# A change to a kernel

A Trainium2 kernel in Tile. Each change is traced through the code before it is run; then its result is given, and at the end why.

## The inputs

From the reference program:

~~~python
D_MODEL = 1024
BATCH = 1
SEQ = 256
DEPTH = 2
GRID_W = 64
CTX_LEN = 256
NORM_EPS = 1e-6
NEG_INF = -1e30
SSD_D_INNER = 1024
SSD_HEAD_DIM = 64
SSD_HEADS = SSD_D_INNER // SSD_HEAD_DIM
SSD_GROUPS = 2
SSD_STATE = 128
SSD_CONV = 5
SSD_CHUNK = 128
SSD_XBC = SSD_D_INNER + 2 * SSD_GROUPS * SSD_STATE
NA_HEADS = 8
NA_HEAD_DIM = 64
NA_WIDTH = NA_HEADS * NA_HEAD_DIM
NA_WIN_ROWS = 8
NA_WIN_COLS = 16
NA_QCOLS = 16
NA_KCOLS = NA_QCOLS + NA_WIN_COLS
CONF_WIDTH = 512
CONF_KERNEL = 31
N_BRANCH = 3
D_FF = 2816
N_EXPERTS = 8
TOP_K = 2
D_FF_EXPERT = 2816
IN_WIDTHS = (SSD_D_INNER, SSD_XBC, SSD_HEADS, SSD_HEADS, NA_WIDTH, NA_WIDTH, NA_WIDTH, 2 * CONF_WIDTH, N_BRANCH * D_MODEL)
IN_COLS = sum(IN_WIDTHS)
kernel_name = 'hybrid_ssd_natten_conformer_moe_dit'
~~~

The reference program's inputs, by name, type and shape:

~~~text
x: float32 [1, 256, 1024]
c: float32 [1, 1024]
ctx: float32 [1, 256, 1024]
c_ctx: float32 [1024]
ada_w: float32 [2, 1024, 6144]
ada_b: float32 [2, 6144]
norm_mix: float32 [2, 1024]
norm_ffn: float32 [2, 1024]
w_in: float32 [2, 1024, 8224]
ssd_conv_w: float32 [2, 5, 1536]
ssd_conv_b: float32 [2, 1536]
ssd_a_log: float32 [2, 2, 16]
ssd_dt_bias: float32 [2, 2, 16]
ssd_d: float32 [2, 16]
ssd_norm: float32 [2, 1024]
ssd_out: float32 [2, 1024, 1024]
na_rpb: float32 [2, 8, 15, 31]
na_out: float32 [2, 512, 1024]
conf_conv_w: float32 [2, 31, 512]
conf_conv_b: float32 [2, 512]
conf_ln_g: float32 [2, 512]
conf_ln_b: float32 [2, 512]
conf_out: float32 [2, 512, 1024]
w_o: float32 [2, 1024, 1024]
ffn_gate: float32 [1, 1024, 2816]
ffn_up: float32 [1, 1024, 2816]
ffn_down: float32 [1, 2816, 1024]
moe_router: float32 [1, 1024, 8]
moe_gate: float32 [1, 8, 1024, 2816]
moe_up: float32 [1, 8, 1024, 2816]
moe_down: float32 [1, 8, 2816, 1024]
final_norm: float32 [1024]
~~~

## The kernel

This version passes the check below. Parts that the changes do not touch are left out, as marked.

~~~python
import math
from contextlib import ExitStack
from itertools import chain
import concourse.bass as bass
import concourse.tile as tile
from concourse import mybir
from concourse._compat import with_exitstack
F32 = mybir.dt.float32
F32R = mybir.dt.float32r
I32 = mybir.dt.int32
AF = mybir.ActivationFunctionType
ALU = mybir.AluOpType
AX = mybir.AxisListType
PSUM = bass.MemoryType.PSUM
D = 1024
KD = D // 128
DEPTH = 2
LC = 256
LL = 256
T = LC + LL
NB = T // 128
H = 16
G = 2
NH = 8
CONF = 512
CK = 31
FF = 2816
NE = 8
EPS = 1e-6
OFF = dict(z=0, xbc=2, q=5, k=6, v=7, glua=8, glug=9, gate=10)
_C = {}
# ... lines 32 to 36 left out
NCOL = _n
_K = {}
# ... lines 39 to 43 left out
NCON = _n
class Body:
    def __init__(self, ctx, tc, a, out, dbg=None, stop=None):
        self.ctx, self.tc, self.a, self.out = ctx, tc, a, out
        self.dbg, self.stop = dbg, stop
        self.nc = tc.nc
        self.bg = []
        ep = ctx.enter_context
        self.cst = ep(tc.tile_pool(name="cst", bufs=1))
        self.pacc = ep(tc.tile_pool(name="pacc", bufs=4, space=PSUM))
        self.pwk = ep(tc.tile_pool(name="pwk", bufs=4, space=PSUM))
    def pools(self, stack, phase, p8, p4, p2, raw, wh, **n2):
        self.n2 = n2
        ep = stack.enter_context
        tp = lambda n, b: ep(self.tc.tile_pool(name=n + phase, bufs=b))
        self.bufs = (raw, wh)
        self.stg, self.hp = tp("stg", 1), tp("hp", 1)
        self.p8, self.p4, self.p2, self.wk = tp("p8", p8), tp("p4", p4), tp("p2", p2), tp("wk", 1)
    def acc(self, name):
        return self.pacc.tile([128, 512], F32, name=name, tag="acc")
    def pw(self, name):
        return self.pwk.tile([128, 512], F32, name=name, tag="pw")
    def t8(self, name, dt=F32):
        return self.p8.tile([128, 1024], dt, name=name, tag="t8")
    def t8c(self, name, dt=F32):
        return self.cst.tile([128, 1024], dt, name=name, tag="t8c", bufs=6)
    def t4(self, name, dt=F32):
        return self.p4.tile([128, 1024], dt, name=name, tag="t4")
    def t2(self, name, dt=F32, tag="t2"):
        return self.p2.tile([128, 512], dt, name=name, tag=tag, bufs=self.n2.get(tag))
    def chunks(self, n, w, name, dt=F32, new=None):
        per = 1024 // w
        r = []
        for i in range(0, n, per):
            t = (new or self.t8)(f"{name}_{i}", dt)
            r += [t[:, j * w:(j + 1) * w] for j in range(min(per, n - i))]
        return r
    def pair(self, n, w, name, new=None):
        r = [], []
        for i in range(0, n, 1024 // w):
            for x, s in zip(r, "HL"):
                x += self.chunks(min(1024 // w, n - i), w, f"{name}{s}{i}", F32R, new if s == "L" else None)
        return r
    def split(self, src, Hd, Ld):
        nc = self.nc
        nc.scalar.activation(Hd, src, AF.Copy)
        nc.vector.tensor_tensor(Ld, src, Hd.bitcast(F32), op=ALU.subtract)
    def raw(self, src, name, tag="raw"):
        t = self.stg.tile([128, 1024], F32, name=name, tag=tag, bufs=self.bufs[0] if tag == "raw" else 1)
        self.nc.sync.dma_start(t, src)
        return t
    def weight(self, src, name, keep=None):
        t = self.raw(src, "r_" + name)
        if keep is not None:
            p = [(self.t8c if keep < 3 else self.t8)(s + name, F32R) for s in "hl"]
            self.split(t, *p)
            return p
        Hd = self.stg.tile([128, 1024], F32R, name="h_" + name, tag="wh", bufs=self.bufs[1])
        Ld = self.stg.tile([128, 1024], F32R, name="l_" + name, tag="wl", bufs=self.bufs[1])
        self.split(t, Hd, Ld)
        return Hd, Ld
    PR = dict(w=10000, ev=5000, conv=0, att=5000, ssd=5000, ada=5000, norm=20000, init=30000)
    def prio(self, what):
        n = self.PR[what]
        return self.tc.high_priority(offset=n) if n else ExitStack()
    def pump(self):
        for job in list(self.bg):
            job[2] += job[1]
            while job[2] > 0:
                try:
                    with self.prio(job[3]):
                        job[2] -= next(job[0])
                except StopIteration:
                    self.bg.remove(job)
                    break
    def spawn(self, gen, rate, what):
        job = [gen, rate, 0.0, what]
        self.bg.append(job)
        return job
    def drain(self, *jobs):
        for job in jobs:
            if job in self.bg:
                self.bg.remove(job)
                for _ in job[0]:
                    pass
    def wstat(self, wu, kc, cols, x, tok, evac, name, early=False):
        mm = self.nc.tensor.matmul
        def prods(o, out, w, i, nk, t0, t1, first):
            for k in range(nk):
                kk = i * nk + k
                wh, wl = (p[:, k, o * 128:(o + 1) * 128] for p in w)
                xh, xl = x[0][kk][:, t0:t1], x[1][kk][:, t0:t1]
                mm(out, wh, xh, start=(first and kk == 0), stop=False, skip_group_check=True)
                mm(out, wh, xl, start=False, stop=False, skip_group_check=True)
                mm(out, wl, xh, start=False, stop=(kk == kc - 1), skip_group_check=True)
# ... lines 139 to 173 left out
        def prods(j, x, out, w, i, nk):
            for k in range(nk):
                kk = i * nk + k
                xh, xl = x[0][kk], x[1][kk]
                mm(out, xh, w[0][:, k, :], start=(kk == 0), stop=False, skip_group_check=True)
                mm(out, xh, w[1][:, k, :], start=False, stop=False, skip_group_check=True)
                mm(out, xl, w[0][:, k, :], start=False, stop=(kk == kc - 1), skip_group_check=True)
# ... lines 181 to 207 left out
    def units(t, per, c0=0, i0=0):
        return lambda c, i: t[(c0 + c) * per + i0 + i]
    @staticmethod
    def tblocks(x, n, w=128):
        return [tuple([p[:, j * w:(j + 1) * w] for p in s] for s in x) for j in n]
    def col(self, name, i=None):
        a, b = _C[name]
        return self.cols[:, a:b] if i is None else self.cols[:, a + i:a + i + 1]
    def con(self, name):
        a, b = _K[name]
        return self.con_t[:, a:b]
    def setup(self):
        nc, a = self.nc, self.a
        self.colt = [self.cst.tile([128, NCOL], F32, name=f"cols{l}") for l in range(DEPTH)]
        nc.sync.dma_start(self.colt[0], a["cols"][0])
        self.nhalf = self.cst.tile([128, 1], F32, name="nhalf")
        nc.gpsimd.memset(self.nhalf, -0.5)
        self.cols = self.colt[0]
        sc = self.cst.tile([128, KD, 32], F32, name="sc")
        nc.gpsimd.memset(sc, 0.0)
        nc.scalar.activation(sc[:, :, 0:2], self.col("c").rearrange("p (s k) -> p k s", s=2), AF.Silu)
        self.sc = sc
        self.mod, self.mc = {}, {}
    def load_x(self, name):
        nc, a = self.nc, self.a
        q = nc.sync if name == "0" else nc.scalar
        t = self.xslot(f"Xl{name}")
        self.X = [self.t8(f"Xc{name}{i}") for i in range(2)] + [t[:, i * D:(i + 1) * D] for i in range(2)]
        for i in range(2):
            q.dma_start(self.X[i], a["ctx"][0, i * 128:(i + 1) * 128, :])
        q.dma_start(t.rearrange("p (b d) -> p b d", b=2), a["x"][0].rearrange("(b p) d -> p b d", p=128))
    def xslot(self, name, dt=F32):
        return self.cst.tile([128, 2048], dt, name=name, tag="xslot")
# ... lines 241 to 245 left out
        first = (l, g) == (0, 0)
# ... lines 247 to 263 left out
    def adas(self, l, gs):
        for g in gs:
            yield from self.ada(l, g)
            if g != 1:
                self.norms(l, g // 2)
    def norms(self, l, which):
        a, b = (((l, 0), 0), ((l, 0), 2)) if which == 0 else (((l, 1), 2), ((l, 2), 0))
        self.mc[l, which] = [self.mod_cols(self.mod[g], j0, f"{which}{n}{l}") for n, (g, j0) in (("s", a), ("c", b))]
    def mod_cols(self, m, j0, name):
        nc = self.nc
        ps = self.pw("mc" + name)
        for b in range(4):
            nc.tensor.transpose(ps[:, b * 128:(b + 1) * 128], m[:, b * 128:(b + 1) * 128], self.con("id"))
        t = self.cst.tile([128, 2, 4, 2], F32, name="mcs" + name, tag="mcs" + name[:2], bufs=1)
        nc.vector.tensor_copy(t, ps.rearrange("p (b j q) -> p j b q", b=4, j=4)[:, j0:j0 + 2, :, 0:2])
        return t.rearrange("p j b s -> p (j b) s")
    def mod_rows(self, m, j0, name, streams):
        nc = self.nc
        t = [self.t8(f"mr{name}{s}") for s in streams]
        sel = self.con("sel").rearrange("p (s j) -> p s j", s=2)
        for i, s in enumerate(streams):
            for j in range(2):
                ps = self.pw(f"mr{name}{s}{j}")
                nc.tensor.matmul(ps, sel[:, s, j0 + j:j0 + j + 1].to_broadcast([128, 128]), m, start=True, stop=True)
                nc.scalar.activation(t[i][:, j * 512:(j + 1) * 512], ps, AF.Copy)
        return dict(zip(streams, t))
    def xnorm(self, b, name, xn=None):
        nc = self.nc
        xn = self.t4("xn" + name) if xn is None else xn
        ss = self.wk.tile([128, 3], F32, name="ss" + name, tag="ss", bufs=2)
# ... lines 294 to 302 left out
    def affine(self, gcol, scale, name):
        nc = self.nc
        av = self.wk.tile([128, KD, 2], F32, name="av" + name, tag="av", bufs=2)
        nc.vector.scalar_tensor_tensor(av, scale, 1.0, gcol[:, :, None].to_broadcast([128, KD, 2]),
                                       op0=ALU.add, op1=ALU.mult)
        return av
    def hmod(self, gcol, shift, scale, name, order=range(NB)):
        nc = self.nc
        av = self.affine(gcol, scale, name)
        H_, L_ = ([self.hp.tile([128, 2048], F32R, name=f"h{s}{name}{i}", tag="h", bufs=4) for i in range(2)] for s in "HL")
# ... lines 313 to 332 left out
    def conv5(self, i, ps, u, name):
        nc = self.nc
        ns = ps.shape[1] // 256
        cvt = self.t2(f"cv{name}{i}", tag="ev")
        cv = cvt.rearrange("p (s t) -> p s t", t=256)[:, :ns]
        ut = u[i][:, T - ns * 256:T]
        with self.prio("w"):
            nc.scalar.activation(ut, ps, AF.Copy)
        x = ut.rearrange("p (s t) -> p s t", t=256)
        w = self.col("cw").rearrange("p (i k) -> p i k", k=5)
        self.taps(x, cv, w[:, i], self.col("cb", i), range(5))
        nc.scalar.activation(ut, cvt[:, :ns * 256], AF.Silu)
    def taps(self, x, y, w, bias, order):
        nc = self.nc
        n = w.shape[1]
        for k in sorted(order, key=lambda k: k != n // 2):
            s = k - n // 2
            if s == 0:
                nc.vector.tensor_scalar(y, x, w[:, k:k + 1], bias, op0=ALU.mult, op1=ALU.add)
                continue
            a, b = max(0, -s), 256 - max(0, s)
            nc.vector.scalar_tensor_tensor(y[:, :, a:b], x[:, :, a + s:b + s], w[:, k:k + 1], y[:, :, a:b], op0=ALU.mult, op1=ALU.add)
    def mix(self, l):
        nc = self.nc
        full = l == 0
        W = lambda name: self.units(self.a["w_in"][l], 4, OFF[name])
# ... lines 359 to 361 left out
        nm = f"L{l}"
# ... lines 363 to 371 left out
            def ev_g(o, ps):
                sg[o] = self.t2(f"sg{nm}{o}")
                nc.scalar.activation(sg[o][:, :nt], ps, AF.Sigmoid)
            def ev_a(o, ps):
                nc.vector.tensor_tensor(cu[o], ps, sg[o][:, :nt], op=ALU.mult)
# ... lines 377 to 380 left out
        def qkv():
            q = self.chunks(4, nt, "q" + nm)
            kT = self.chunks(4, T, "kT" + nm)
            v = self.chunks(NB, 512, "v" + nm)
            self.wstat(W("q"), KD, 512, h, tok, lambda o, ps: nc.scalar.activation(q[o], ps, AF.Copy, scale=0.125), "q" + nm)
            self.wstat(W("k"), KD, 512, h, (0, T), lambda o, ps: nc.scalar.activation(kT[o], ps, AF.Copy), "k" + nm)
            self.wmov(W("v"), KD, 512, self.tblocks(h, range(NB)), lambda i, c, ps: nc.scalar.activation(v[i], ps, AF.Copy), "v" + nm)
            r[1] = self.pair(4, nt, f"o{l}")
            jobs[1] = self.spawn(self.attention(l, q, kT, v, nt, r[1]), self.RATE["att"][l], "att")
        def xbc():
            u = self.u = self.chunks(12, T, "u" + nm, new=self.t8c)
            xtok = (0, T) if full else (lambda o: (0, T) if o < 10 else (LC, T))
            self.wstat(W("xbc"), KD, 1536, h, xtok, lambda o, ps: self.conv5(o, ps, u, nm), "xbc" + nm)
        def ssd():
            jobs[0] = self.spawn(self.ssd(l, nt), self.RATE["ssd"][l], "ssd")
        def z():
            zs = self.chunks(KD, nt, "z" + nm)
            self.wstat(W("z"), KD, D, h, tok, lambda o, ps: nc.scalar.activation(zs[o], ps, AF.Silu), "z" + nm)
            if jobs[0] not in self.bg:
                jobs[0] = self.spawn(iter(()), self.RATE["ssd"][l], "ssd")
            jobs[0][0] = chain(jobs[0][0], self.ssd_norm(l, zs, nt))
        def branch(b):
            self.drain(jobs[b])
            name, x, kc = ((("ssd_out", self.y_, 8) if b == 0 else ("na_out", r[1], 4)) if b < 2 else ("conf_out", self.c_, 4))
            if self.dump(("y", "att", "conf")[b], x):
                return True
            add = r.get("merged")
            self.project(l, gates[b], x, kc, self.units(a[name][l], kc // 2), nt, add, name)
            r.setdefault("merged", gates[b])
# ... lines 410 to 436 left out
    ORDER = ("glu dt qkv xbc g1 ssd p1 g2 p2 z g0 p0", "glu dt qkv xbc g1 ssd p1 g2 p2 z g0 p0")
    RATE = dict(conv=(2.0, 2.5), att=(5.0, 4.0), ssd=(7.0, 10.0), ada=(0.35, 0.6))
    def gate(self, l, br, tok):
        nt = tok[1] - tok[0]
        g = self.chunks(KD, nt, f"g{l}{br}")
        self.wstat(self.units(self.a["w_in"][l], 4, OFF["gate"] + 2 * br), KD, D, self.h, tok,
                   lambda o, ps: self.nc.scalar.activation(g[o], ps, AF.Sigmoid), f"wg{l}{br}")
        return g
    def project(self, l, g, x, kc, wu, nt, add, name):
        nc = self.nc
        def ev(o, ps):
            nc.vector.tensor_tensor(g[o], ps, g[o], op=ALU.mult)
            if add is not None:
                nc.vector.tensor_tensor(add[o], add[o], g[o], op=ALU.add)
        self.wstat(wu, kc, D, x, (0, nt), ev, f"wb{l}{name}")
    def dump(self, stop, p):
        if self.stop != stop:
            return False
        for n, x in zip("HL", p):
            for i, t in enumerate(x):
                self.nc.sync.dma_start(self.dbg[n][:, i, :], t.bitcast(F32))
        return True
    def out_res(self, wu, kc, x, blks, name, late=True):
        nc = self.nc
        t0 = min(blks)
        def ev(i, c, ps):
            cs = slice(c * 512, (c + 1) * 512)
            t = self.t2(f"or{name}{i}{c}", tag="ev")
            nc.vector.tensor_tensor(t, ps, self.mrow[blks[i] // 2][:, cs], op=ALU.mult)
            xs = self.X[blks[i]][:, cs]
            nc.vector.tensor_tensor(xs, xs, t, op=ALU.add)
        self.wmov(wu, kc, D, self.tblocks(x, [b - t0 for b in blks]), ev, name, late)
    def attention(self, l, q, kT, v, nt, o_):
        nc = self.nc
        streams = ([(0, 256, False)] if l == 0 else []) + [(nt - 256, 512, True)]
        for q0, nk, lat in streams:
            nkb = nk // 128
            for hp in range(4):
                po = self.pw(f"po{l}{q0}{hp}")
                for j in range(2):
# ... lines 477 to 479 left out
                    P = [self.t2(f"P{tag}{qb}") for qb in range(nk // 256)]
                    P = P if lat else [P[0][:, 0:256], P[0][:, 256:512]]
                    PT = self.t4("PT" + tag).rearrange("p (k t) -> p k t", t=256)
                    st = self.wk.tile([128, 2, 6], F32, name="st" + tag, tag="ast", bufs=2)
                    if lat:
                        bt = self.t2("bt" + tag).rearrange("p (b k) -> p b k", b=2)
                        nc.sync.dma_start(bt, self.a["bias"][l, hh])
                        for qb in range(2):
                            ps = self.pw(f"S{tag}{qb}")
                            nc.tensor.matmul(ps, qh[:, q0 + qb * 128:q0 + (qb + 1) * 128], kh, start=True, stop=True)
                            nc.vector.tensor_tensor(P[qb][:, 256:512], ps[:, 256:512], bt[:, qb, :], op=ALU.add)
                            nc.vector.tensor_reduce(st[:, qb, 0:1], ps[:, 0:256], axis=AX.X, op=ALU.max)
                            nc.vector.tensor_reduce(st[:, qb, 1:2], P[qb][:, 256:512], axis=AX.X, op=ALU.max)
                            nc.vector.tensor_scalar(st[:, qb, 2:3], st[:, qb, 0:1], st[:, qb, 1:2], -1.0, op0=ALU.max, op1=ALU.mult)
                            nc.scalar.activation(P[qb][:, 0:256], ps[:, 0:256], AF.Exp, bias=st[:, qb, 2:3], accum_out=st[:, qb, 3:4])
                            nc.scalar.activation(P[qb][:, 256:512], P[qb][:, 256:512], AF.Exp, bias=st[:, qb, 2:3], accum_out=st[:, qb, 4:5])
                        nc.vector.tensor_tensor(st[:, :, 5], st[:, :, 3], st[:, :, 4], op=ALU.add)
                    else:
                        ps = self.pw(f"S{tag}")
                        for qb in range(2):
                            nc.tensor.matmul(ps[:, qb * 256:(qb + 1) * 256], qh[:, q0 + qb * 128:q0 + (qb + 1) * 128],
                                             kh[:, 0:256], start=True, stop=True)
                        nc.vector.tensor_reduce(st[:, :, 2], ps.rearrange("p (b k) -> p b k", b=2), axis=AX.X, op=ALU.max, negate=True)
                        for qb in range(2):
                            nc.scalar.activation(P[qb], ps[:, qb * 256:(qb + 1) * 256], AF.Exp, bias=st[:, qb, 2:3], accum_out=st[:, qb, 5:6])
                    nc.vector.reciprocal(st[:, :, 5], st[:, :, 5])
                    for qb in range(2):
                        nc.vector.tensor_scalar(P[qb], P[qb], st[:, qb, 5:6], None, op0=ALU.mult)
                        pt = self.pw(f"PT{tag}{qb}")
                        for kb in range(nkb):
# ... lines 510 to 512 left out
                    for kb in range(nkb):
                        nc.tensor.matmul(po[64 * j:64 * j + 64, 0:256], v[kb][:, hh * 64:(hh + 1) * 64], PT[:, kb, :],
                                         start=(kb == 0), stop=(kb == nkb - 1), skip_group_check=True)
                    yield 3.6 if lat else 1.6
                self.split(po[:, 0:256], o_[0][hp][:, q0:q0 + 256], o_[1][hp][:, q0:q0 + 256])
    def conv31(self, cu, cv, nt):
        w = self.col("fw").rearrange("p (i k) -> p i k", k=CK)
        v = lambda t: t.rearrange("p (s t) -> p s t", t=256)
        order = sorted(range(CK), key=lambda k: k != CK // 2)
        for i in range(4):
            for k in order:
                self.taps(v(cu[i]), v(cv[i]), w[:, i], self.col("fb", i), (k,))
                yield 0.56 * nt / 512
    def conformer(self, l, cu, cv, nt):
        nc = self.nc
        yield from self.conv31(cu, cv, nt)
        ps = self.pw(f"lnm{l}")
        for i in range(4):
            nc.tensor.matmul(ps[:, :nt], self.con("ones"), cv[i], start=(i == 0), stop=(i == 3))
        pq = self.pw(f"rcln{l}")
        for i in range(4):
            nc.vector.scalar_tensor_tensor(cv[i], ps[:, :nt], -1.0 / CONF, cv[i], op0=ALU.mult, op1=ALU.add)
            sq = self.t2(f"lsq{l}{i}", tag="hm")[:, :nt]
            nc.scalar.activation(sq, cv[i], AF.Square)
            self.rowsum(pq, sq, nt, i, 4)
            yield 1.0
        r = self.rowrs(pq, nt, CONF, f"ln{l}")
        yield 2.0
        if l == 0:
            t = self.xslot("cL", F32R)
# ... lines 543 to 545 left out
        for i in range(4):
            nc.vector.tensor_tensor(cv[i], cv[i], r, op=ALU.mult)
            nc.scalar.activation(cv[i], cv[i], AF.Silu, bias=self.col("lb", i), scale=self.col("lg", i))
            self.split(cv[i], c_[0][i], c_[1][i])
            yield 1.0
    def rowsum(self, ps, sq, nt, i, n):
        for b in range(nt // 128):
            self.nc.tensor.matmul(ps[:, b:b + 1], sq[:, b * 128:(b + 1) * 128], self.con("ones")[:, 0:1],
                                  start=(i == 0 and b == 0), stop=(i == n - 1), skip_group_check=True)
    def rowrs(self, ps, nt, width, name):
        nc = self.nc
        nb = nt // 128
        r = self.wk.tile([128, NB], F32, name="rr" + name, tag="rr", bufs=2)[:, :nb]
        nc.vector.tensor_scalar(r, ps[:, :nb], 1.0 / width, EPS, op0=ALU.mult, op1=ALU.add)
        nc.gpsimd.tensor_tensor(r, r, self.nhalf.to_broadcast([128, nb]), op=ALU.pow)
        pr = self.pw("rb" + name)
        for b in range(nb):
            nc.tensor.transpose(pr[:, b * 128:(b + 1) * 128], r[:, b:b + 1].to_broadcast([128, 128]), self.con("id"))
        return pr[:, :nt]
    def dt_path(self, l):
        nc = self.nc
        nm = f"{l}"
        w = self.t2("wdt" + nm)[:, :KD * 32].rearrange("p (k n) -> p k n", k=KD)
        wH = self.t2("wdtH" + nm, F32R)[:, :KD * 32].rearrange("p (k n) -> p k n", k=KD)
        wL = self.t2("wdtL" + nm, F32R)[:, :KD * 32].rearrange("p (k n) -> p k n", k=KD)
        with self.prio("w"):
            nc.sync.dma_start(w, self.a["w_dt"][l])
            self.split(w, wH, wL)
        ps = self.acc("dt" + nm)
        for k in range(KD):
            nc.tensor.matmul(ps[0:32, :], wH[:, k, :], self.h[0][k], start=(k == 0), stop=False)
            nc.tensor.matmul(ps[0:32, :], wH[:, k, :], self.h[1][k], start=False, stop=False)
            nc.tensor.matmul(ps[0:32, :], wL[:, k, :], self.h[0][k], start=False, stop=(k == KD - 1))
        dT = self.t2("dT" + nm)
        nc.scalar.activation(dT[0:32, :], ps[0:32, :], AF.Copy)
        pt = self.pw("dtt" + nm)
        for b in range(NB):
            nc.tensor.transpose(pt[:, b * 32:(b + 1) * 32], dT[0:32, b * 128:(b + 1) * 128], self.con("id")[0:32, 0:32])
        n = NB * 32
        tmp = self.t2("dtt" + nm)
        x, e, zt, y = (tmp[:, i * n:(i + 1) * n] for i in range(4))
        b3 = lambda t: t.rearrange("p (b h) -> p b h", b=NB)
# ... lines 588 to 601 left out
        big = lambda s: self.wk.tile([128, NB, 2, H], F32, name=s + nm, tag=s, bufs=1)
# ... lines 603 to 605 left out
        ea = self.wk.tile([128, 32], F32, name="ea" + nm, tag="ea", bufs=1)
        nc.scalar.activation(ea, self.col("alog"), AF.Exp)
        dA = self.t2("dtA" + nm)[:, :n]
        nc.vector.scalar_tensor_tensor(b3(dA), b3(fl(dt)), -1.0, bc(ea), op0=ALU.mult, op1=ALU.mult)
        dA4 = dA.rearrange("p (b r h) -> p b r h", b=NB, r=2)
# ... lines 611 to 622 left out
    def xs_t(self, b, half, name):
        ps = self.pw(f"xt{name}{b}{half}")
        for i in range(4):
            self.nc.tensor.transpose(ps[:, i * 128:(i + 1) * 128], self.u[half * 4 + i][:, b * 128:(b + 1) * 128], self.con("id"))
        return ps
    def ssd(self, l, nt):
        nc = self.nc
        full = l == 0
        nm = f"S{l}"
# ... lines 632 to 634 left out
        def states(b, dirs):
            pb = self.pw(f"bt{nm}{b}")
            for g in range(G):
                nc.tensor.transpose(pb[:, g * 128:(g + 1) * 128], u[8 + g][:, b * 128:(b + 1) * 128], self.con("id"))
            Bp = self.t2(f"Bp{nm}{b}")[:, :256]
            nc.scalar.activation(Bp, pb[:, :256], AF.Copy)
            for g in range(G):
                px = self.xs_t(b, g, "s" + nm)
                for r in dirs:
                    xe = self.t2(f"xe{nm}{b}{r}{g}")
                    nc.vector.tensor_tensor(hd(xe), hd(px), hb(we, b, r, g), op=ALU.mult)
                    ps = self.pw(f"st{nm}{b}{r}{g}")
                    nc.tensor.matmul(ps, Bp[:, g * 128:(g + 1) * 128], xe, start=True, stop=True)
                    yield r, g, ps
        def step(dst, prev, b, r, g, ps):
            sl = slice(g * 512, (g + 1) * 512)
            if prev is None:
                nc.scalar.activation(dst[:, sl], ps, AF.Copy)
                return
            nc.vector.tensor_tensor(hd(dst[:, sl]), hd(prev[:, sl]), hb(cd, b, r, g), op=ALU.mult)
            nc.vector.tensor_tensor(dst[:, sl], dst[:, sl], ps, op=ALU.add)
        def hst(name):
            return self.t8(f"hs{nm}{name}0"), self.t8(f"hs{nm}{name}1")
        (f1, b0), (ff, fb) = hst("c"), hst("f")
        s0 = self.t4(f"s0{nm}")
        for r, g, ps in states(0, (0, 1)):
            step((f1, s0)[r], None, 0, r, g, ps)
            yield 0.8
        for r, g, ps in states(1, (0, 1)):
            if r == 0:
                step(ff, f1, 1, 0, g, ps)
            else:
                step(b0, None, 1, 1, g, ps)
                step(fb, b0, 0, 1, g, s0[:, g * 512:(g + 1) * 512])
            yield 1.8
        if full:
            yield from self.ssd_y(nm, 0, (None, b0))
            yield from self.ssd_y(nm, 1, (f1, None))
        lf1, lb0 = hst("l")
        for r, g, ps in states(2, (0,)):
            step(lf1, ff, 2, 0, g, ps)
            yield 1.8
        for r, g, ps in states(3, (1,)):
            step(lb0, fb, 3, 1, g, ps)
            yield 1.8
        yield from self.ssd_y(nm, 2, (ff, lb0))
        yield from self.ssd_y(nm, 3, (lf1, fb))
    def ssd_norm(self, l, zs, nt):
        nc, u, nm = self.nc, self.u, f"S{l}"
        t0 = T - nt
        pq = self.pw("rcy" + nm)
        for j in range(KD):
            y = u[j][:, t0:T]
            nc.vector.tensor_tensor(y, y, zs[j], op=ALU.mult)
            sq = self.t2(f"ysq{nm}{j}", tag="hm")[:, :nt]
            nc.scalar.activation(sq, y, AF.Square)
            self.rowsum(pq, sq, nt, j, KD)
            yield 1.0
        r = self.rowrs(pq, nt, D, "y" + nm)
        yield 2.0
        y_ = self.y_ = self.pair(KD, nt, "y" + nm, self.t8c)
        for j in range(KD):
            y = u[j][:, t0:T]
            nc.vector.scalar_tensor_tensor(y, y, self.col("sn", j), r, op0=ALU.mult, op1=ALU.mult)
            self.split(y, y_[0][j], y_[1][j])
            yield 1.0
    def ssd_y(self, nm, b, hin):
        nc = self.nc
# ... lines 703 to 705 left out
        ecs = self.wk.tile([128, 2, H], F32, name=f"ecs{nm}{b}", tag="ecs", bufs=2)
        nc.scalar.activation(ecs, cs[:, b], AF.Exp)
        psc = self.pw(f"sc{nm}{b}")
        for g in range(G):
            nc.tensor.matmul(psc[:, g * 128:(g + 1) * 128], u[8 + g][:, bs], u[10 + g][:, bs], start=True, stop=True)
        scm = self.t2(f"scm{nm}{b}").rearrange("p (r g l) -> p r g l", r=2, g=G)
        for r in range(2):
            msk = self.con("le" if r == 0 else "ge")
            nc.vector.tensor_tensor(scm[:, r], psc[:, :256].rearrange("p (g l) -> p g l", g=G),
                                    msk[:, None, :].to_broadcast([128, G, 128]), op=ALU.mult)
        for g in range(G):
            px = self.xs_t(b, g, "y" + nm)
            xd = {}
            for r in range(2):
                xd[r] = self.t2(f"xd{nm}{b}{g}{r}")
                nc.vector.tensor_tensor(hd(xd[r]), hd(px), dt[:, b, r, g * 8:(g + 1) * 8, None].to_broadcast([128, 8, 64]), op=ALU.mult)
            pd = self.pw(f"yd{nm}{b}{g}")
            for r in range(2):
                for hq in range(2):
# ... lines 725 to 728 left out
                    M = self.t2(f"M{nm}{b}{g}{r}{hq}").rearrange("p (h l) -> p h l", h=4)
# ... lines 730 to 733 left out
                    for i in range(4):
                        hl = hq * 4 + i
                        nc.tensor.matmul(pd[64 * (i % 2):64 * (i % 2) + 64, (hl // 2) * 128:(hl // 2 + 1) * 128],
                                         xd[r][:, hl * 64:(hl + 1) * 64], M[:, i, :],
                                         start=(r == 0 and hl < 2), stop=(r == 1 and hl > 5), skip_group_check=True)
                    yield 1.8
            prev = None
            for r in range(2):
                if hin[r] is None:
                    continue
                rep = self.t2(f"rep{nm}{b}{g}{r}")
                nc.scalar.activation(hd(rep), ecs[:, r, g * 8:(g + 1) * 8, None].to_broadcast([128, 8, 64]), AF.Copy)
                pe = self.pw(f"pe{nm}{b}{g}{r}")
# ... lines 747 to 751 left out
                E = self.t2(f"E{nm}{b}{g}{r}")
# ... lines 753 to 758 left out
            for i in range(4):
                y = u[g * 4 + i][:, bs]
                nc.vector.scalar_tensor_tensor(y, y, self.col("dsk", g * 4 + i), prev[:, i * 128:(i + 1) * 128], op0=ALU.mult, op1=ALU.add)
            yield 3.0
    def ffn(self, i):
        nc = self.nc
        for half, (b0, nb) in enumerate(((0, 2), (2, 2), (4, 2))):
            nf = min(nb * 4, FF // 128 - b0 * 4)
            f_ = self.pair(nf, T, f"f{half}")
            for c in range(b0, b0 + nb):
                n = min(512, FF - c * 512)
                gs = {}
                def ev_g(o, ps):
                    gs[o] = self.t2(f"fs{c}{o}")
                    nc.scalar.activation(gs[o], ps, AF.Silu)
                def ev_u(o, ps):
                    nc.vector.tensor_tensor(gs[o], ps, gs[o], op=ALU.mult)
                    k = (c - b0) * 4 + o
                    self.split(gs[o], f_[0][k], f_[1][k])
# ... lines 778 to 780 left out
    def route(self, shift, scale):
# ... lines 782 to 786 left out
        def tl(*s):
            w = math.prod(s)
            t = tr[:, used[0]:used[0] + w]
            used[0] += w
            if len(s) == 2:
                t = t.rearrange("p (a b) -> p a b", b=s[1])
            elif len(s) == 3:
                t = t.rearrange("p (a b c) -> p a b c", b=s[1], c=s[2])
            return t
# ... lines 796 to 808 left out
        self.grow = self.cst.tile([128, D], F32, name="grow")
# ... lines 810 to 852 left out
        for b in range(2):
            for k in range(KD):
                mm(pl[:, b * NE:(b + 1) * NE], xT[k // 4][:, (k % 4) * 256 + b * 128:(k % 4) * 256 + (b + 1) * 128], wr[:, k, :],
                   start=(k == 0 and b == 0), stop=(k == KD - 1), skip_group_check=True)
            nc.vector.scalar_tensor_tensor(lg[:, b], pl[:, b * NE:(b + 1) * NE], ss[:, b, 2:3], rsh, op0=ALU.mult, op1=ALU.add)
        if self.stop == "lg":
# ... lines 859 to 864 left out
        def ranks(v, r, c1, c2, sh, low):
            me, ot = v[..., :, None].to_broadcast(sh), v[..., None, :].to_broadcast(sh)
            nc.vector.tensor_tensor(c1, ot, me, op=ALU.is_gt)
            nc.vector.tensor_tensor(c2, ot, me, op=ALU.is_equal)
            nc.vector.tensor_tensor(c2, c2, low, op=ALU.mult)
            nc.vector.tensor_tensor(c1, c1, c2, op=ALU.add)
            nc.vector.tensor_reduce(r, c1, axis=AX.X, op=ALU.add)
        ranks(lg, rk, t1, t2_, big, low[:, None].to_broadcast(big))
        mask = self.cst.tile([128, 2, NE], F32R, name="emask")
# ... lines 874 to 884 left out
        eid, self.eidi = tl(NE), self.cst.tile([128, NE], I32, name="eidi")
# ... lines 886 to 890 left out
        self.posr, self.comr = (self.cst.tile([128, 2, NE], F32, name=n) for n in ("posr", "comr"))
# ... lines 892 to 895 left out
        m8, w, comb, t3 = tl(2, 8), tl(2, 3), tl(2, NE), tl(2, NE)
        for b in range(2):
            nc.vector.max(m8[:, b, :], lg[:, b, :])
        nc.vector.tensor_tensor(w[:, :, 0], m8[:, :, 1], m8[:, :, 0], op=ALU.subtract)
        nc.scalar.activation(w[:, :, 1], w[:, :, 0], AF.Exp)
        nc.vector.tensor_scalar(w[:, :, 0], w[:, :, 1], 1.0, None, op0=ALU.add)
        nc.vector.reciprocal(w[:, :, 0], w[:, :, 0])
        nc.vector.tensor_tensor(w[:, :, 1], w[:, :, 1], w[:, :, 0], op=ALU.mult)
        for b in range(2):
            nc.vector.tensor_scalar(comb[:, b], rk[:, b], 0.0, w[:, b, 0:1], op0=ALU.is_equal, op1=ALU.mult)
            nc.vector.tensor_scalar(t3[:, b], rk[:, b], 1.0, w[:, b, 1:2], op0=ALU.is_equal, op1=ALU.mult)
        nc.vector.tensor_tensor(comb, comb, t3, op=ALU.add)
        nc.vector.tensor_tensor(t1, pmb, comb[:, :, None, :].to_broadcast(big), op=ALU.mult)
        nc.vector.tensor_reduce(self.comr, t1, axis=AX.X, op=ALU.add)
        cn, self.cnti = tl(NE), self.cst.tile([128, NE], I32, name="cnti")
        nc.vector.tensor_tensor(c1, pm, cnt[:, None, :].to_broadcast(sq), op=ALU.mult)
        nc.vector.tensor_reduce(cn, c1, axis=AX.X, op=ALU.add)
        nc.vector.tensor_copy(self.cnti, cn)
        if self.stop == "route":
            nc.sync.dma_start(self.dbg["posr"], self.posr)
            nc.sync.dma_start(self.dbg["comr"], self.comr)
            nc.sync.dma_start(self.dbg["eid"], eid)
            return
        self.hx = [[self.t8c(f"hx{s}{b}", F32R) for b in range(2)] for s in "HL"]
        for b in range(2):
            xn = xs[b]
            nc.scalar.activation(xn, self.X[b0 + b], AF.Copy, scale=ss[:, b, 2:3])
            nc.vector.tensor_tensor(xn, xn, avr, op=ALU.mult)
            nc.vector.tensor_tensor(xn, xn, shr, op=ALU.add)
            self.split(xn, self.hx[0][b], self.hx[1][b])
    def moe(self):
        nc = self.nc
        ea = self.ea
        first = self.slots("0", ((0, 0, 128), (0, 128, 64)), "g0")
        r0 = self.expert("0", 0, first, "e0")
        n = 0
        for _ in self.others((((1, 0, 128), (2, 0, 128)), ((3, 0, 128), (4, 0, 128)), ((5, 0, 64), (6, 0, 64)), ((7, 0, 64),))):
            n += 1
            if n % self.EVERY == 0:
                next(r0, None)
        for _ in r0:
            pass
        for lim, blocks in ((1, ((1, 128, 128), (2, 128, 128))), (5, ((5, 64, 64), (6, 64, 64))), (0, ((0, 192, 64),))):
            cn = nc.values_load(self.cnti[0:1, lim:lim + 1], min_val=0, max_val=256)
            with self.tc.If(cn > blocks[0][1]):
                g = self.slots(f"x{lim}", blocks, "g")
                for j, (r, _, _) in enumerate(blocks):
                    for _ in self.expert(f"x{lim}{r}", r, [g[j]], "eh"):
                        pass
        b0 = LC // 128
        for b in range(2):
            nc.vector.tensor_tensor(ea[b], ea[b], self.grow, op=ALU.mult)
            nc.vector.tensor_tensor(self.X[b0 + b], self.X[b0 + b], ea[b], op=ALU.add)
    EVERY = 6
    def others(self, pairs):
        for i, p in enumerate(pairs):
            if i == 0:
                g = self.slots("p0", p, "g")
            nxt = []
            for j, (r, _, _) in enumerate(p):
                more = None
                if j == len(p) - 1 and i + 1 < len(pairs):
                    def more():
                        nxt.extend(self.slots(f"p{i + 1}", pairs[i + 1], "g"))
                yield from self.expert(f"r{r}", r, [g[j]], "eh", more)
            g = nxt
    def slots(self, nm, blocks, tag):
        nc = self.nc
        mm = nc.tensor.matmul
        nb = len(blocks)
        wide = [b[2] == 128 for b in blocks]
        oh = [self.t2(f"oh{nm}{b}", F32R, "oh") for b in range(2)]
        ohT = self.t2(f"ohT{nm}", F32R, "ohT")
        for b in range(2):
            for j, (r, s0, m) in enumerate(blocks):
                nc.vector.tensor_scalar(oh[b][:, j * 128:(j + 1) * 128].rearrange("p (c s) -> p c s", s=m),
                                        self.con("iota")[:, None, s0:s0 + m].to_broadcast([128, 128 // m, m]),
                                        self.posr[:, b, r:r + 1], None, op0=ALU.is_equal)
        pt = self.pw(f"ohp{nm}")
        for j in range(nb):
            for b in range(2):
                sl = slice(j * 256 + b * 128, j * 256 + (b + 1) * 128)
                nc.tensor.transpose(pt[:, sl], oh[b].bitcast(F32)[:, j * 128:(j + 1) * 128], self.con("id"))
        nc.scalar.activation(ohT[:, :nb * 256], pt[:, :nb * 256], AF.Copy)
        oT = [ohT[:, j * 256:(j + 1) * 256] for j in range(nb)]
        if all(wide) or not any(wide):
            g = [self.p8.tile([128, KD * nb * 128], F32R, name=f"g{p}{nm}", tag=tag + p, bufs=1) for p in ("HL" if wide[0] else "H")]
            n = nb * 128
            for k in range(KD):
                ps = self.pw(f"eg{nm}{k}")
                for p in range(2):
                    for b in range(2):
                        mm(ps[:, p * n:(p + 1) * n], self.hx[p][b][:, k * 128:(k + 1) * 128], oh[b][:, :n],
                           start=(p == 0 and b == 0), stop=(p == 1 and b == 1), skip_group_check=True)
                for p in range(2):
                    ev = nc.vector.tensor_copy if p else nc.scalar.copy
                    if wide[0]:
                        ev(g[p][:, k * n:(k + 1) * n], ps[:, p * n:(p + 1) * n])
                    else:
                        half = lambda t: t.rearrange("p (j c s) -> p j c s", c=2, s=64)[:, :, p]
                        ev(half(g[0][:, k * n:(k + 1) * n]), half(ps[:, p * n:(p + 1) * n]))
            return [([[t[:, k * n + j * 128:k * n + (j + 1) * 128] for k in range(KD)] for t in g], oT[j]) for j in range(nb)]
        gt = [self.p8.tile([128, D], F32R, name=f"g{p}{nm}", tag=tag + p, bufs=1) for p in "HLP"]
        for k in range(KD):
            ps = self.pw(f"eg{nm}{k}")
            for p in range(2):
                for o, c, w in ((p * 128, 0, 128), (256 + p * 64, 128, 64)):
                    for b in range(2):
                        mm(ps[:, o:o + w], self.hx[p][b][:, k * 128:(k + 1) * 128], oh[b][:, c:c + w],
                           start=(p == 0 and b == 0 and c == 0), stop=(p == 1 and b == 1 and c > 0), skip_group_check=True)
            for p in range(3):
                ev = nc.vector.tensor_copy if p == 1 else nc.scalar.copy
                ev(gt[p][:, k * 128:(k + 1) * 128], ps[:, p * 128:(p + 1) * 128])
        bl = [[t[:, k * 128:(k + 1) * 128] for k in range(KD)] for t in gt]
        return [(bl[:2], oT[0]), (bl[2:], oT[1])]
    def stream(self, wu, c0, kc, cols, xs, evac, name):
        mm = self.nc.tensor.matmul
        for c in range(-(-cols // 512)):
# ... lines 1014 to 1016 left out
            for i in range(kc // nk):
# ... lines 1018 to 1020 left out
                for j, x in enumerate(xs):
                    for k in range(nk):
                        kk = i * nk + k
                        ops = ((x[0], 0), (x[0], 1), (x[1], 0)) if len(x) == 2 else ((x[0], 0), (x[0], 1))
                        for q, (st, p) in enumerate(ops):
                            mm(ps[j][:, :n], st[kk], w[p][:, k, :], start=(kk == 0 and q == 0),
                               stop=(kk == kc - 1 and q == len(ops) - 1), skip_group_check=True)
                    if (i + 1) * nk == kc:
                        with self.prio("ev"):
                            evac(j, c, ps[j][:, :n])
                yield
    def expert(self, nm, r, blocks, eh, more=None):
        nc = self.nc
# ... lines 1034 to 1036 left out
        W = lambda t, per: (lambda c, i: self.a[t][0][bass.ds(e, 1), c * per + i].rearrange("e p n -> p (e n)"))
# ... lines 1038 to 1040 left out
        ht = [[self.p8.tile([128, fc * 128], F32R, name=f"h{p}{nm}", tag=eh + p, bufs=1) for p in ("HL" if w else "H" if one else "P")] for w in wide]
        for c0 in range(-(-FF // 512)):
            n = min(512, FF - c0 * 512)
            gs = {}
            def turned(t, j, s):
                pt = self.pw(f"e{s}{nm}{c0}{j}")
                for o in range(n // 128):
                    nc.tensor.transpose(pt[:, o * 128:(o + 1) * 128], t[:, o * 128:(o + 1) * 128], self.con("id"))
                pt = pt[:, :n].rearrange("p (o c s) -> p o c s", c=2, s=64)
                t = t[:, :n // 2].rearrange("p (o s) -> p o s", s=64)
                nc.scalar.activation(t, pt[:, :, 1], AF.Copy)
                nc.vector.tensor_tensor(t, pt[:, :, 0], t, op=ALU.add)
                return t
            def ev_g(j, c, ps):
                t = gs[j] = self.t2(f"es{nm}{c0}{j}")[:, :n]
                if wide[j]:
                    nc.scalar.activation(t, ps, AF.Silu)
                else:
                    nc.scalar.activation(t, ps, AF.Copy)
                    gs[j] = turned(t, j, "s")
                    nc.scalar.activation(gs[j], gs[j], AF.Silu)
            def ev_u(j, c, ps):
# ... lines 1063 to 1070 left out
                else:
                    u = self.t2(f"eu{nm}{c0}{j}")[:, :n]
                    nc.scalar.activation(u, ps, AF.Copy)
                    u = turned(u, j, "t")
                    nc.vector.tensor_tensor(u, u, t, op=ALU.mult)
                    v = ht[j][0][:, c0 * 512:c0 * 512 + n].rearrange("p (o c s) -> p o c s", c=2, s=64)
                    self.split(u, v[:, :, 0], v[:, :, 1])
            yield from self.stream(W("moe_gate", 4), c0, KD, n, xs, ev_g, f"eg{nm}{c0}")
            yield from self.stream(W("moe_up", 4), c0, KD, n, xs, ev_u, f"eu{nm}{c0}")
        if more:
            more()
        y_ = [[self.p8.tile([128, D], F32R, name=f"y{p}{nm}{j}", tag="y" + p if one else ("g0H", "g0L", "g0P", "g0Q")[2 * j + "HL".index(p)], bufs=1) for p in "HL"] for j in range(len(blocks))]
        def ev_d(j, c, ps):
            cs = slice(c * 512, (c + 1) * 512)
            self.split(ps, y_[j][0][:, cs], y_[j][1][:, cs])
            if j < len(blocks) - 1:
                return
            for b in range(2):
                pc = self.pw(f"ec{nm}{b}{c}")
                ops = [(oT, y[:, cs]) for (_, oT), ys in zip(blocks, y_) for y in ys]
                for q, (oT, y) in enumerate(ops):
                    mm(pc, oT[:, b * 128:(b + 1) * 128], y, start=(q == 0), stop=(q == len(ops) - 1))
                dst = self.ea[b][:, cs]
                nc.vector.scalar_tensor_tensor(dst, pc, self.comr[:, b, r:r + 1], dst, op0=ALU.mult, op1=ALU.add)
        hb = lambda t: [t[:, k * 128:(k + 1) * 128] for k in range(fc)]
        yield from self.stream(W("moe_down", FF // 256), 0, fc, D, [[hb(t) for t in h] for h in ht], ev_d, f"ed{nm}")
    def final(self):
        nc = self.nc
        fn = self.p8.tile([128, D], F32, name="fn", tag="yH")
        src = self.a["final_norm"]
        nc.sync.dma_start(fn, bass.AP(tensor=src.tensor, offset=src.offset, ap=[[0, 128], [1, D]]))
        for b in range(2):
            xn = self.xnorm(LC // 128 + b, f"z{b}", self.p8.tile([128, D], F32, name=f"fx{b}", tag="gH" if b else "gL"))
            nc.vector.tensor_tensor(xn, xn, fn, op=ALU.mult)
            nc.sync.dma_start(self.out[0, b * 128:(b + 1) * 128, :], xn)
    def run(self):
# ... lines 1107 to 1109 left out
        with ExitStack() as st:
            self.pools(st, "a", 14, 2, 8, 3, 2, hm=2, ev=3, mod=3)
            with self.prio("init"):
                job = self.adas(0, (0,))
                for _ in range(KD):
                    next(job)
                self.con_t = self.cst.tile([128, NCON], F32, name="con_t")
                nc.sync.dma_start(self.con_t, self.a["con"])
                self.load_x("0")
                nc.sync.dma_start(self.colt[1], self.a["cols"][1])
                for _ in job:
                    pass
            for l in range(DEPTH):
                self.cols = self.colt[l]
                streams = (0, 1) if l == 0 else (1,)
                with self.prio("norm"):
                    self.h = self.hmod(self.col("nmix"), *self.mc[l, 0], f"m{l}", (2, 3, 0, 1) if l else range(NB))
                if self.dump("h", self.h):
                    return
                jobs = [self.spawn(self.adas(0, (1, 2)), self.RATE["ada"][0], "ada")] if l == 0 else []
                self.mix(l)
                if self.stop in ("u", "dt", "att", "conf", "y", "merged"):
                    return
                if self.dump("x1", (self.X,)):
                    return
                if l == 0:
                    self.drain(*jobs)
                    with self.prio("norm"):
                        self.h = self.hmod(self.col("nffn"), *self.mc[0, 1], f"f{l}")
                    self.mrow = self.mod_rows(self.mod[0, 2], 2, f"f{l}", streams)
                    jobs = [self.spawn(self.adas(1, range(3)), self.RATE["ada"][1], "ada")]
                    self.ffn(0)
                    self.drain(*jobs)
                    if self.dump("x2", (self.X,)):
                        return
            self.route(*self.mc[1, 1])
            if self.stop in ("lg", "route"):
                return
        with ExitStack() as st:
            self.pools(st, "m", 1, 1, 8, 4, 3, oh=2, ohT=3)
            self.moe()
            self.final()
@with_exitstack
def tile_kernel(ctx: ExitStack, tc: tile.TileContext, a, out, dbg=None, stop=None):
    Body(ctx, tc, a, out, dbg, stop).run()
def _pack(x, c, ctx, c_ctx, ada_w, ada_b, norm_mix, norm_ffn, w_in, ssd_conv_w, ssd_conv_b, ssd_a_log, ssd_dt_bias,
          ssd_d, ssd_norm, ssd_out, na_rpb, na_out, conf_conv_w, conf_conv_b, conf_ln_g, conf_ln_b, conf_out, w_o,
          ffn_gate, ffn_up, ffn_down, moe_router, moe_gate, moe_up, moe_down, final_norm):
    import numpy as np
    f = lambda t: np.ascontiguousarray(np.asarray(t))
    ch = lambda t: np.asarray(t).reshape(-1, 128).T
    cols = np.zeros((DEPTH, 128, NCOL), np.float32)
    adab = np.zeros((DEPTH, 3, 128, 512), np.float32)
    for l in range(DEPTH):
        def put(name, v):
            a, b = _C[name]
            cols[l, :, a:b] = v
        put("c", np.concatenate([ch(c_ctx), ch(np.asarray(c)[0])], 1))
        put("nmix", ch(norm_mix[l]))
        put("nffn", ch(norm_ffn[l]))
        put("cw", np.asarray(ssd_conv_w[l]).reshape(5, 12, 128).transpose(2, 1, 0).reshape(128, 60))
        put("cb", ch(ssd_conv_b[l]))
        put("fw", np.asarray(conf_conv_w[l]).reshape(CK, 4, 128).transpose(2, 1, 0).reshape(128, 4 * CK))
        put("fb", ch(conf_conv_b[l]))
        put("lg", ch(conf_ln_g[l]))
        put("lb", ch(conf_ln_b[l]))
        put("dsk", ch(np.repeat(np.asarray(ssd_d[l]), 64)))
        put("sn", ch(ssd_norm[l]))
        put("alog", np.broadcast_to(np.asarray(ssd_a_log[l]).reshape(1, 32), (128, 32)))
        put("dtb", np.broadcast_to(np.asarray(ssd_dt_bias[l]).reshape(1, 32), (128, 32)))
        put("rt", np.asarray(moe_router[0]).reshape(8, 128, 8).transpose(1, 0, 2).reshape(128, 64))
        ab = np.asarray(ada_b[l]).reshape(3, 4, 512)
        for s in range(2):
            adab[l, :, s::32, :] = ab
    con = np.zeros((128, NCON), np.float32)
    def putc(name, v):
        a, b = _K[name]
        con[:, a:b] = v
# ... lines 1188 to 1213 left out
    def units(w):
        w = np.asarray(w)
        lead, (K, N) = w.shape[:-2], w.shape[-2:]
        r = []
        for c in range(0, N, 512):
            n = min(512, N - c)
            nk = 1024 // n
            t = w[..., c:c + n].reshape(lead + (K // (128 * nk), nk, 128, n))
            r.append(np.moveaxis(t, -3, -2).reshape(lead + (K // (128 * nk), 128, 1024)))
        return np.concatenate(r, axis=len(lead))
# ... lines 1224 to 1233 left out
def kernel(**inputs):
    import concourse.bacc as _bacc
    from concourse.bass_utils import run_bass_kernel_spmd as _run
    arrays = {f"in_{k}_dram": v for k, v in _pack(**inputs).items()}
    nc = _bacc.Bacc("TRN2", target_bir_lowering=False, num_devices=1)
    a = {k[3:-5]: nc.dram_tensor(k, v.shape, mybir.dt.from_np(v.dtype), kind="ExternalInput").ap() for k, v in arrays.items()}
    out = nc.dram_tensor("out_0_dram", (1, LL, D), F32, kind="ExternalOutput").ap()
    with tile.TileContext(nc) as tc:
        tile_kernel(tc, a, out)
    r = _run(nc, [arrays], core_ids=[0])
    return r.results[0]["out_0_dram"]
~~~

## The check

Each version is built for the chip and then run in the instruction-level simulator with its race detector on. The run must end, and the outputs must be finite and agree with the reference within bounds. A version can fail by a data race, a semaphore race, a deadlock, NaN or inf, wrong values, a read of memory that it has not written, or a refusal by the build. The simulator fills memory that was never written with NaN and refuses most reads of bytes that still belong to an earlier tile. Tile gives a tile its slot at its first write; tiles of one tag take their slots in the order in which the code first writes them, while other ready work may be reordered; a deadlock over slots is found when the kernel is built.

## Change 1, to the kernel above

~~~diff
--- before.py
+++ after.py
@@ -926,12 +926,13 @@
     def moe(self):
         nc = self.nc
         ea = self.ea
-        first = self.slots("0", ((0, 0, 128), (0, 128, 64)), "g0")
-        r0 = self.expert("0", 0, first, "e0")
+        def largest():
+            yield from self.expert("0", 0, self.slots("0", ((0, 0, 128), (0, 128, 64)), "g0"), "e0")
+        r0 = largest()
         n = 0
         for _ in self.others((((1, 0, 128), (2, 0, 128)), ((3, 0, 128), (4, 0, 128)), ((5, 0, 64), (6, 0, 64)), ((7, 0, 64),))):
             n += 1
-            if n % self.EVERY == 0:
+            if n >= self.EVERY[0] and (n - self.EVERY[0]) % self.EVERY[1] == 0:
                 next(r0, None)
         for _ in r0:
             pass
@@ -946,7 +947,7 @@
         for b in range(2):
             nc.vector.tensor_tensor(ea[b], ea[b], self.grow, op=ALU.mult)
             nc.vector.tensor_tensor(self.X[b0 + b], self.X[b0 + b], ea[b], op=ALU.add)
-    EVERY = 6
+    EVERY = 264, 3
     def others(self, pairs):
         for i, p in enumerate(pairs):
             if i == 0:
@@ -1146,7 +1147,7 @@
             if self.stop in ("lg", "route"):
                 return
         with ExitStack() as st:
-            self.pools(st, "m", 1, 1, 8, 4, 3, oh=2, ohT=3)
+            self.pools(st, "m", 1, 1, 3, 5, 4, oh=2, ohT=3)
             self.moe()
             self.final()
 @with_exitstack
~~~

### Trace

1. Hunk by hunk.
   - `largest()` defers `self.slots("0", ...)` to the first `next(r0, None)`. This moves tags oh, ohT, g0H, g0L, g0P and pw.
   - The step condition now reads `self.EVERY[0]` and `self.EVERY[1]`.
   - `EVERY = 264, 3` replaces 6.
   - `pools(... 1, 1, 3, 5, 4 ...)` cuts the t2 tag from 8 to 3 slots, raises raw from 4 to 5, and raises wh and wl from 3 to 4.

2. Trip counts. `stream` yields once per i. With n=512, a unit holds 1024 // 512 = 2 k blocks, so a gate or up call takes 4 yields. The last call has n=256 and takes 2. One expert takes 5·8 + 4 = 44 yields, then down takes 2·11 = 22, which gives 66. Seven experts give 462. Count 264 is the last yield of r4, and (462−264)/3 + 1 = 67 calls follow, so `largest` about finishes inside the loop and `for _ in r0` takes any rest. The counts agree with the constants.

3. Does anything read slots "0" data before it is written? `slots` is evaluated as the argument before `expert` starts, and `posr` and `hx` come from `route`. `self.ea[b]` accumulates in another order, which only moves rounding. This closes.

4. ohT has three slots. The new write order is p0, p1, p2, "0", p3. At "0", p0 is dead. p1's last reader is r4's `ev_d`, emitted before yield 264, so p3 also finds a slot. oh has two, and each pair is consumed inside its own `slots`. g0H, g0L and g0P are written by `gt`, then by `y_` under the same tags after gate and up; that order inside expert "0" is unchanged.

5. Space. t2 tiles are 512·4 = 2 KiB, so 5 fewer saves 10 KiB. raw adds 4 KiB, and wh and wl add 4 KiB each. Net growth is 2 KiB per partition. The total cannot be formed from the printed lines.

6. Are three t2 slots enough? Users are `es` (`gs[j]`) from gate until up's evacuation, and `eu` in the narrow branch. Expert "0" has two blocks, so `gs[0]` and `gs[1]` live together through its up call. After 264, r5, r6 and r7 are narrow: each chunk holds `es` and then also needs `eu`, since `nc.vector.tensor_tensor(u, u, t, op=ALU.mult)` reads both. That is four at once if the periods overlap.

7. The overlap by hand. Number r5's steps from 0; r0 step k follows r5 step 3k−1.
   - r5 step 3 writes es c0, and step 7 writes eu c0; both then retire.
   - r0 step 3, after r5 step 8, writes gs[0] and gs[1].
   - r5 step 11 writes es c1. Three slots are now held.
   - r5 step 15 wants eu c1.
   - r0's `ev_u`, the reader that frees gs[0] and gs[1], is r0 step 7, after r5 step 20.

   es c1 cannot retire without eu c1. So eu c1 needs gs[0] or gs[1] to be freed by work coded later.

8. Can r0 step 7 be scheduled ahead? Its `ps` tiles were first written at step 4, before r5 step 12. Its matmuls need only weights, and the stalled t2 alone does not stop those. So the matmuls may run early.
   - gs[1] is narrow. Its release needs r0's own `u`, a t2 tile coded after eu c1 and es c2. Tag order bars that.
   - gs[0] is the wide block. The body of wide `ev_u` is left out. The result must reach `ht` as [ff, token] blocks for `hb`, while `stream` yields [token, ff], so a turn through PSUM is implied. The Trainium skill's TensorE page says that TensorE transpose output goes to PSUM, and only the tags acc and pw exist there.

9. Can that PSUM tile be had? `turned(u, j, "t")` of eu c1 first writes a pw tile, coded earlier. A pw tile for gs[0] must follow it in tag order. It waits for `u`, `u` waits for gs[0], and gs[0] waits for the pw tile. If acc were used, and the stream sums sit in acc, the list is r0 two, r5 up c1 one, r5 gate c2 one: all four held. r5's step 20 sum comes next in order and cannot be written either, because up c1 is stuck on eu c1 and gate c2's `es` follows eu c1 in t2 order. Both routes close a cycle. Only a wide branch that drops gs[0] before any turn would escape, and those lines are unseen.

10. The raw and wh increases do not help, since the stall is in t2. The `If` blocks come after `r0` ends and are not reached. No unordered access was found; Tile adds the waits.

11. Weighing. The t2 cut to three meets four tiles live at once, at r5's second chunk beside expert "0"'s first, and the release of those slots lies behind later tiles of the same tags. A slot deadlock found when the kernel is built is the forecast. The hidden wide `ev_u` is the remaining doubt.

Verdict before the run: it deadlocks (chance of passing: 14 in 100).

### Result

The version deadlocked.

~~~text
DeadlockException: Deadlock detected!
Tile eur510_17047 (needed by I-17048, InstActivation from kernel.py::1074) is waiting for a slot of tag 't2' of pool 'p2m' (bufs=3); all of that tag's slots are held by es000_16916, es001_16922, esr510_16962.
Tile eg010_0_17215 (needed by I-17223, InstMatmult from kernel.py::1027) is waiting for a slot of tag 'acc' of pool 'pacc' (bufs=4); all of that tag's slots are held by egr520_0_17059, eu000_1_16973, eur510_0_16990, eur520_0_17126.
Tile h_eg010_1_17266 (needed by I-17268, InstActivation from kernel.py::89) is waiting for a slot of tag 'wh' of pool 'stgm' (bufs=4); all of that tag's slots are held by h_eg010_0_17219, h_egr530_0_17236, h_egr530_1_17246, h_egr530_2_17256.
Tile r_eur530_2_17337 (needed by I-17338, InstDMACopy from kernel.py::93) is waiting for a slot of tag 'raw' of pool 'stgm' (bufs=5); all of that tag's slots are held by r_eg010_1_17264, r_eg010_2_17321, r_egr530_3_17280, r_eur530_0_17301, r_eur530_1_17311.
If the tiles on a line above must be live at the same time, raise bufs= for their tag or give some of them another tag.
  line 1242, in kernel: with tile.TileContext(nc) as tc:
~~~

## Trying a fix

Step 7 found it: `eur510` finds the three 't2' slots held by `es000`, `es001` and `es510`, whose releases lie behind it. The acc, wh and raw lines follow. Four slots are needed; step 5's unknown total makes returning raw to 4 the safe payment.

~~~diff
--- before.py
+++ after.py
@@ -1148,5 +1148,5 @@
                 return
         with ExitStack() as st:
-            self.pools(st, "m", 1, 1, 3, 5, 4, oh=2, ohT=3)
+            self.pools(st, "m", 1, 1, 4, 4, 4, oh=2, ohT=3)
             self.moe()
             self.final()
~~~

In code order the printed tiles need at most four t2 slots: two `es` of expert "0", plus `es` and `eu` of a narrow expert. Space equals the passing kernel's: t2 gives back 8 KiB, wh and wl take 8 KiB, raw is unchanged. The deferred start and deeper wh and wl stay. The hidden wide `ev_u` could need further t2 tiles; that is the main risk. Chance of passing: 88 in 100.

The patched version passed the check.

The run confirms that `4, 4, 4` removes the stall; the patched version was not run on a chip. The patch cures the fault for the check and gives up the raise of `raw` to 5 and one slot of the cut of `t2`, which now goes from eight to four. No run tested `raw` 5 beside four `t2` slots. "`es510`" should be `esr510_16962`. That the release of `es000` lies behind `eur510` rests on the left-out wide `ev_u`. No other printed place needs mending.

## Why change 1 failed

The check's statement gives the rule: tiles of one tag are first written in the order of the code. In straight code, outside `If` and other control-flow blocks, a tag therefore has enough slots when it has as many as there are tiles live at one point of that order, counted over both interleaved generators. With fewer, the last use of some holder, although coded later, must be able to run before the waiting tile is written. Before the change `t2` had eight slots, twice the four that the printed lines need in the changed order, and that version passed with two experts side by side.

On a chip. The build stops while the instructions are being ordered, so no program exists and nothing reaches a chip.

The trace in hindsight. Steps 6 and 7 decided it; their four tiles are those of the message.

Step 9 is false in its `acc` aside. "r0 two, r5 up c1 one, r5 gate c2 one" should be one of r0 (`eu000_1`), `eur510_0`, `egr520_0` and `eur520_0`. "r5's step 20 sum comes next in order and cannot be written either" is false, since `eur520_0` holds a slot.

Steps 8 and 9 guessed at the wide `ev_u`. The result settles that `es000` stays held; whether the turn waits for a `pw` tile, as step 9 reasoned, is not shown, and the message has no `pw` line.

To carry over. When a change cuts the slots of a tag, or moves how generators that share the tag interleave, count the tiles of all of them that are live at the same step. Where they exceed the slots, check that some holder's release can run without the waiting tile or a later tile of that tag.
